# Two transformer blocks with attention, a gated recurrence and feed-forward layers

A Trainium2 kernel in raw Bass, and a series of changes to it. Each change is traced through the code, then its result is given.

The kernel records the steps of two transformer blocks into five Python `Queue` objects, one per engine, and `play` then issues each queue on its own engine. Activations lie in SBUF as eight chunks of 128 features by 1024 tokens, and the operands of the projections are cut into a high and a low part; the matmuls write eight PSUM banks used singly or as pairs. `Buf` keeps the tokens of the last writer and the readers of a buffer, `Ring` hands buffers out in turn, and a token is a semaphore with the count that must be reached. Each `Dma` object owns one semaphore that grows by 16 per transfer, and transfers are started from the sync queue. Where a scope is closed and its SBUF is given to new buffers, `fence()` and the tokens of stores still in flight are waited for.

## The inputs

The reference program's inputs, by name, type and shape:

~~~text
x: float32 [1, 1024, 1024]
p: float32 [1, 1, 1024, 256]
norm_mix: float32 [1, 1024]
w_in: float32 [1, 1024, 4096]
w_pool: float32 [1, 4, 128, 128]
pool_scale: float32 [1, 512]
w_branch_a: float32 [1, 512, 1024]
w_branch_b: float32 [1, 512, 1024]
w_out: float32 [1, 1024, 1024]
norm_ffn: float32 [1, 1024]
w_ffn_gate: float32 [1, 1024, 2816]
w_ffn_up: float32 [1, 1024, 2816]
w_ffn_down: float32 [1, 2816, 1024]
norm_ple: float32 [1, 1024]
w_ple_gate: float32 [1, 1024, 1024]
w_ple_proj: float32 [1, 256, 1024]
norm_final: float32 [1024]
c_2: float32 [1, 1024]
w_ada_2: float32 [1, 1024, 6144]
b_ada_2: float32 [1, 6144]
pre_mix_g_2: float32 [1, 1024]
w_in_2: float32 [1, 1024, 2824]
ml_conv_w_2: float32 [1, 4, 1024]
ml_conv_b_2: float32 [1, 1024]
ml_i_b_2: float32 [1, 4]
ml_f_b_2: float32 [1, 4]
ml_norm_g_2: float32 [1, 4, 128]
attn_sinks_2: float32 [1, 8]
attn_norm_g_2: float32 [1, 512]
w_out_2: float32 [1, 1024, 1024]
post_mix_g_2: float32 [1, 1024]
pre_ffn_g_2: float32 [1, 1024]
w_up_2: float32 [1, 1024, 5632]
ffn_conv_w_2: float32 [1, 3, 5632]
ffn_conv_b_2: float32 [1, 5632]
w_down_2: float32 [1, 2816, 1024]
post_ffn_g_2: float32 [1, 1024]
~~~

## The kernel

This version passes the check below. Parts that the changes do not touch are left out, as marked.

~~~python
from contextlib import ExitStack
import numpy as np
import concourse.bass as bass
from concourse import mybir
F32 = mybir.dt.float32
F32R = mybir.dt.float32r
BF16 = mybir.dt.bfloat16
ACT = mybir.ActivationFunctionType
ALU = mybir.AluOpType
AX = mybir.AxisListType
P = 128
T = 1024
D = 1024
KD = D // P
NB = T // P
HALF = 512
NH = T // HALF
EPS = 1e-6
NEG = -1e30
D_POOL = 512
WINDOWS = (2, 4, 8, 16)
D_SB = 512
SB_DIM = 64
D_FF = 2816
KF = D_FF // P
PLE = 256
ML_H, ML_D = 4, 128
ML_CONV = 4
AT_H, AT_KV, AT_DIM = 8, 2, 64
FFN_CONV = 3
FFN_GROUP = 2
EXACT_FROM = 16.0
VEC = {}
# ... lines 34 to 44 left out
N_VEC = _columns()
CONST = {}
N_CONST = 0
# ... lines 48 to 51 left out
def constants():
    p, j = np.arange(P)[:, None], np.arange(P)[None, :]
    table = np.zeros((P, N_CONST), np.float32)
    def put(name, value):
        table[:, CONST[name]:CONST[name] + value.shape[1]] = value
# ... lines 57 to 76 left out
    rope = np.concatenate([np.tile(cos, (4, 1)), np.tile(sin, (4, 1))], axis=1)
    return table, np.ascontiguousarray(rope)
class Queue:
    def __init__(self, sem):
        self.sem, self.count, self.steps, self.passed = sem, 0, [], {}
    def wait(self, *tokens):
        for t in tokens:
            if t is None:
                continue
            if isinstance(t, list):
                self.wait(*t)
            elif self.passed.get(id(t[0]), 0) < t[1]:
                self.passed[id(t[0])] = t[1]
                self.steps.append(("wait", t[0], t[1]))
    def do(self, step, *tokens):
        self.wait(*tokens)
        self.steps.append(("do", step, None))
    def mark(self, step, *tokens):
        self.wait(*tokens)
        self.count += 1
        self.steps.append(("do", step, (self.sem, 1)))
        return (self.sem, self.count)
    def now(self):
        return (self.sem, self.count) if self.count else None
    def play(self, engine):
        for kind, a, b in self.steps:
            if kind == "wait":
                engine.wait_ge(a, b)
            else:
                made = a(engine)
                if b is not None:
                    made.then_inc(b[0], b[1])
class Buf:
    def __init__(self, ap, busy=None):
        self.ap, self.ready, self.busy = ap, [], list(busy or [])
    def written(self, *tokens):
        self.ready, self.busy = list(tokens), []
    def used(self, *tokens):
        self.busy += tokens
class Ring:
    def __init__(self, bufs):
        self.bufs, self.at = bufs, 0
    def take(self):
        b = self.bufs[self.at % len(self.bufs)]
        self.at += 1
        return b
def two_blocks(nc, io):
    with ExitStack() as ctx:
        def sb_in(scope, name, shape, dt=F32):
            return scope.enter_context(nc.sbuf_tensor(name, shape, dt))
        def sb(name, shape, dt=F32):
            return sb_in(ctx, name, shape, dt)
        def sem(name):
            return ctx.enter_context(nc.semaphore(name))
        sync = Queue(sem("s_sync"))
        act = Queue(sem("s_scalar"))
        dve = Queue(sem("s_vector"))
        pe = Queue(sem("s_tensor"))
        pool = Queue(sem("s_gpsimd"))
        class Dma:
            def __init__(self, name):
                self.sem, self.count = sem(name), 0
            def start(self, queue, out, in_, *tokens):
                queue.wait(*tokens)
                self.count += 16
                queue.steps.append(("do", lambda e: e.dma_start(out, in_), (self.sem, 16)))
                return (self.sem, self.count)
        def fence():
            return [q.now() for q in (act, dve, pe, pool) if q.now()]
        consts = sb("consts", [P, N_CONST])
        vecs = sb("vecs", [P, N_VEC])
# ... lines 148 to 150 left out
        mod = sb("mod", [P, 6 * KD])
        gain = sb("gain", [P, 4 * KD])
        w_raw = sb("w_raw", [P, 2, 1024])
        w_hi = sb("w_hi", [P, 2, 1024], F32R)
# ... lines 155 to 159 left out
        psum_mem = ctx.enter_context(nc.psum_tensor("psum_mem", [P, 8, HALF], F32))
        tmps = Ring([Buf(tmp_mem[:, i, :]) for i in range(2)])
        banks = [Buf(psum_mem[:, b, :]) for b in range(8)]
        class Pair:
            def __init__(self, i):
                self.i = i
                self.ap = psum_mem[:, 2 * i:2 * i + 2, :].rearrange("p a b -> p (a b)")
            @property
            def busy(self):
                return banks[2 * self.i].busy + banks[2 * self.i + 1].busy
            def half(self, n):
                return psum_mem[:, 2 * self.i + n, :]
            def written(self, *tokens):
                for b in (2 * self.i, 2 * self.i + 1):
                    banks[b].written(*tokens)
            @property
            def ready(self):
                return banks[2 * self.i].ready
            def used(self, *tokens):
                for b in (2 * self.i, 2 * self.i + 1):
                    banks[b].used(*tokens)
        pairs = Ring([Pair(i) for i in range(4)])
        def const(name, n=P, rows=P):
            return consts[0:rows, CONST[name]:CONST[name] + n]
        def vec(name, i=0, n=1):
            return vecs[:, VEC[name] + i:VEC[name] + i + n]
        def load(dma, out, in_, *w):
            return dma.start(sync, out, in_, *w)
        def a_act(out, in_, func, *w, bias=0.0, scale=1.0):
            return act.mark(lambda e: e.activation(out, in_, func, bias=bias, scale=scale), *w)
        def a_copy(out, in_, *w):
            return act.mark(lambda e: e.copy(out, in_), *w)
        def v_copy(out, in_, *w):
            return dve.mark(lambda e: e.tensor_copy(out, in_), *w)
        def v_tt(out, a, b, op, *w):
            return dve.mark(lambda e: e.tensor_tensor(out, a, b, op), *w)
        def v_ts(out, a, s1, op0, *w, s2=None, op1=None):
            if op1 is None:
                return dve.mark(lambda e: e.tensor_scalar(out, a, s1, None, op0), *w)
            return dve.mark(lambda e: e.tensor_scalar(out, a, s1, s2, op0, op1), *w)
        def v_stt(out, a, s, b, op0, op1, *w):
            return dve.mark(lambda e: e.scalar_tensor_tensor(out=out, in0=a, scalar=s, in1=b, op0=op0, op1=op1), *w)
        def g_tt(out, a, b, op, *w):
            return pool.mark(lambda e: e.tensor_tensor(out, a, b, op), *w)
        def mm(out, lhsT, rhs, start, stop, *w):
            pe.do(lambda e: e.matmul(out, lhsT, rhs, start=start, stop=stop, skip_group_check=True), *w)
        def mm_mark(out, lhsT, rhs, start, stop, *w):
            return pe.mark(lambda e: e.matmul(out, lhsT, rhs, start=start, stop=stop, skip_group_check=True), *w)
        def transpose(out, in_, *w, rows=P):
            ident = consts[0:rows, CONST["ident"]:CONST["ident"] + rows]
            return pe.mark(lambda e: e.transpose(out, in_, ident), *w)
        def split(hi, lo, src, *w, bias=None):
            if bias is None:
                t_hi = a_copy(hi, src, *w)
                t_lo = v_tt(lo, src, hi.bitcast(F32), ALU.subtract, t_hi)
            else:
                t_hi = a_act(hi, src, ACT.Identity, *w, bias=bias)
                t_lo = v_stt(lo, src, bias, hi.bitcast(F32), ALU.add, ALU.subtract, t_hi)
            return [t_hi, t_lo]
# ... lines 219 to 263 left out
        class Weights:
            def __init__(self):
                self.raw = [Buf(w_raw[:, i, :]) for i in range(2)]
                self.dma = [Dma(f"w_load{i}") for i in range(2)]
                self.hi = [Buf(w_hi[:, i, :]) for i in range(2)]
                self.lo = [Buf(w_lo[:, i, :]) for i in range(2)]
                self.loaded = self.cut = self.taken = 0
# ... lines 271 to 278 left out
            def split(self):
                n, i = self.cut, self.cut % 2
                if n >= len(units):
                    return
                self.load()
                self.cut += 1
                width = units[n][1].shape[-1]
                raw, hi, lo = self.raw[i], self.hi[i], self.lo[i]
                t_hi = a_copy(hi.ap[:, 0:width], raw.ap[:, 0:width], raw.ready, hi.busy)
                t_lo = g_tt(lo.ap[:, 0:width], raw.ap[:, 0:width], hi.ap[:, 0:width].bitcast(F32), ALU.subtract,
                            t_hi, raw.ready, lo.busy)
                raw.used(t_hi, t_lo)
                hi.written(t_hi)
                lo.written(t_lo)
            def take(self, name):
                n, i = self.taken, self.taken % 2
                assert units[n][0] == name, (units[n][0], name)
                self.taken += 1
                while self.cut < self.taken:
                    self.split()
                return self.hi[i], self.lo[i]
            def ahead(self):
                while self.cut < min(self.taken + 1, len(units)):
                    self.split()
# ... lines 303 to 324 left out
        def one(name, rhs, blocks=tuple(range(KD)), unit=None):
            out = pairs.take()
            if unit is None:
                unit = weights.take(name)
                weights.ahead()
            for _ in project_steps(out, unit, blocks, rhs, out.busy):
                pass
            return out, out.ready[0]
        def two(names, rhs):
# ... lines 334 to 345 left out
            return [(out, out.ready[0]) for out in outs]
        dma_const, dma_vec = Dma("dma_const"), Dma("dma_vec")
        t_const = load(dma_const, consts[:, :], io["consts"])
        t_vec = load(dma_vec, vecs[:, :], io["vecs"])
        dma_x = [Dma(f"dma_x{k}") for k in range(KD)]
        out_dma = Dma("dma_out")
        dma_misc = Dma("dma_misc")
        t_ib = v_copy(ident_bf[:, :], const("ident"), t_const)
        t_cb = v_copy(causal_bf[:, :], const("causal_neg"), t_const)
        t_bb = v_copy(band_bf[:, :], const("band_neg", 2 * P), t_const)
        for q in (pe, act, dve, pool):
            q.wait(t_const, t_vec)
        pe.wait(t_ib, t_cb, t_bb)
        h_busy = [[] for _ in range(KD)]
        h_ready = [[] for _ in range(KD)]
        def h_rhs(ks=range(KD)):
            return [(h_hi[:, k, :], h_lo[:, k, :], h_ready[k]) for k in ks]
        def h_used(mark):
            for k in range(KD):
                h_busy[k].append(mark)
        class SquareSum:
            def __init__(self, row):
                self.row, self.n, self.total = row, 0, None
            def add(self, ap, ready, scale=1.0):
                row = self.row
                self.n += 1
                if self.n == 1:
                    self.total = t_sq = a_act(row.ap, ap, ACT.Square, ready, row.busy, scale=scale)
                else:
                    t = tmps.take()
                    t_sq = a_act(t.ap, ap, ACT.Square, ready, t.busy, scale=scale)
                    add = v_tt if self.n >= KD - 1 else g_tt
                    self.total = add(row.ap, row.ap, t.ap, ALU.add, self.total, t_sq)
                    t.written(t_sq)
                    t.used(self.total)
                return t_sq
            def inverse(self, eps=None, total=None):
                row, total = self.row, total or self.total
                out = pairs.take()
                mark = None
                for half in range(NH):
                    cols = slice(half * HALF, (half + 1) * HALF)
                    mark = mm_mark(out.half(half), const("ones"), row.ap[:, cols], True, True, total, out.busy)
                out.written(mark)
                t_std = a_act(row.ap, out.ap, ACT.Sqrt, mark, bias=eps or eps_col[:, 0:1], scale=1.0 / D)
                out.used(t_std)
                t_inv = dve.mark(lambda e: e.reciprocal(row.ap, row.ap), t_std)
                row.written(t_inv)
        eps_col = sb("eps_col", [P, 2])
        t_eps = [dve.mark(lambda e: e.memset(eps_col[:, 0:1], EPS)),
                 dve.mark(lambda e: e.memset(eps_col[:, 1:2], EPS * EPS))]
        act.wait(t_eps)
        def scaled_to_h(k, c, g):
            t_hi = a_act(h_hi[:, k, :], c.ap, ACT.Copy, c.ready, h_busy[k], scale=g)
            t_lo = v_stt(h_lo[:, k, :], c.ap, g, h_hi[:, k, :].bitcast(F32), ALU.mult, ALU.subtract, t_hi,
                         h_busy[k])
            c.used(t_hi, t_lo)
            h_ready[k], h_busy[k] = [t_hi, t_lo], []
        def unscale(out, ps, *w, factor=1.0, rows=slice(0, P)):
# ... lines 405 to 409 left out
            return t
        def normed_to_h(chunks, row, gains, shifts):
            for k, c in enumerate(chunks):
                t = tmps.take()
                t_h = v_stt(t.ap, c.ap, gains(k), row.ap, ALU.mult, ALU.mult, c.ready, row.ready, t.busy)
                c.used(t_h)
                t.written(t_h)
                made = split(h_hi[:, k, :], h_lo[:, k, :], t.ap, t_h, h_busy[k], bias=shifts(k))
                t.used(*made)
                h_ready[k], h_busy[k] = made, []
# ... lines 420 to 427 left out
        def finish(chunks):
            for k, c in enumerate(chunks):
                t = out_dma.start(sync, io["out"][k], c.ap, c.ready)
            sync.wait(t)
# ... lines 432 to 446 left out
        free = fence()
        act.wait(free)
        dve.wait(free)
        pool.wait(free)
        pads = [[Buf(sb_in(attn, f"q_pad{i}{par}", [P, T])[:, :]) for par in range(2)] for i in range(2)]
        k_feat = [Buf(sb_in(attn, f"k_feat{i}", [P, T])[:, :]) for i in range(2)]
        v_tok = [Buf(sb_in(attn, f"v_tok{i}", [P, T])[:, :]) for i in range(2)]
        pad_zero = []
        for side in pads:
            for par in range(2):
                other = slice(64, 128) if par == 0 else slice(0, 64)
                pad_zero.append(dve.mark((lambda o: lambda e: e.memset(o, 0.0))(side[par].ap[other, :])))
        pe.wait(pad_zero)
        proj_pair = Pair(3)
        def head_rows(par):
            return slice(64 * par, 64 * par + 64)
# ... lines 463 to 470 left out
        def take_k(j, ps, mark):
            k = k_feat[j % 2]
            t = unscale(k.ap, ps, mark, k.busy)
            ps.used(t)
            k.written(t)
# ... lines 476 to 560 left out
        def weigh(tile):
            n, z = tile["at"][5], tile["z"]
            a_t = tile["a"] = a_ring.take()
            t = a_act(a_t.ap[:, 0:n], z.ap[:, 0:n], ACT.Exp, z.ready, a_t.busy)
            z.used(t)
            a_t.written(t)
# ... lines 567 to 619 left out
        PAD = 16
# ... lines 621 to 706 left out
        merged_to_h(KD - 1)
        outer.close()
        free = fence()
        resident = ExitStack()
        x = load_x(resident, "x_block1", io["x"], free)
        total = SquareSum(norm_row)
        for m in range(KD):
            ps, mark = one("w_out", h_rhs())
            h_used(mark)
            t = v_tt(x[m].ap, x[m].ap, ps.ap, ALU.add, mark, x[m].ready)
            ps.used(t)
            x[m].written(t)
            x[m].used(total.add(x[m].ap, t))
        for k in range(KD):
            scaled_to_h(k, x[k], vec("norm_ffn", k))
        def feed_forward(names, activate, add, start):
            with ExitStack() as s:
                hid_hi = [sb_in(s, f"hid_hi_{names[0]}{i}", [P, FFN_GROUP, T], F32R) for i in range(2)]
                hid_lo = [sb_in(s, f"hid_lo_{names[0]}{i}", [P, FFN_GROUP, T], F32R) for i in range(2)]
                free = fence()
                act.wait(free)
                dve.wait(free)
                ready = [[None] * FFN_GROUP for _ in range(2)]
                busy = [[], []]
                for g in range(n_groups + 1):
                    if g < n_groups:
                        side = g % 2
                        for i in range(FFN_GROUP):
                            t = activate(g * FFN_GROUP + i, start if g + i == 0 else None)
                            made = split(hid_hi[side][:, i, :], hid_lo[side][:, i, :], t.ap, t.ready, busy[side])
                            t.used(*made)
                            ready[side][i] = made
                    if g > 0:
                        side = (g - 1) % 2
                        rhs = [(hid_hi[side][:, i, :], hid_lo[side][:, i, :], ready[side][i])
                               for i in range(FFN_GROUP)]
                        for half in range(2):
                            unit = weights.take("w_down")
                            weights.ahead()
                            for mi in range(4):
                                m = 4 * half + mi
                                ps, mark = one("w_down", rhs, tuple(mi * FFN_GROUP + i for i in range(FFN_GROUP)), unit)
                                add(g - 1, m, ps, mark)
                        busy[side] = [mark]
# ... lines 751 to 831 left out
        def park(chunks, ks=range(KD)):
            done = []
            for k in ks:
                c = chunks[k]
                t = dma_x[k].start(sync, io["x_park"][k], c.ap, c.ready)
                c.used(t)
                done.append(t)
            return done
        parked = []
        ple_total = SquareSum(norm_row)
        feed_forward(("a",), gated_chunk_and_more, add_to_x, total.inverse)
        for _ in modulation:
            pass
        ada.close()
        t = v_stt(gain[:, 0:KD], mod[:, KD:2 * KD], 1.0, vec("pre_mix_g", 0, KD), ALU.add, ALU.mult, mod_ready)
        t = [v_tt(gain[:, 0:KD], gain[:, 0:KD], vec("norm_final", 0, KD), ALU.mult, t),
             v_tt(gain[:, KD:2 * KD], mod[:, 2 * KD:3 * KD], vec("post_mix_g", 0, KD), ALU.mult),
             v_stt(gain[:, 2 * KD:3 * KD], mod[:, 4 * KD:5 * KD], 1.0, vec("pre_ffn_g", 0, KD), ALU.add, ALU.mult),
             v_tt(gain[:, 3 * KD:4 * KD], mod[:, 5 * KD:6 * KD], vec("post_ffn_g", 0, KD), ALU.mult)]
        act.wait(t, mod_ready)
        dve.wait(t)
        free = fence()
        dve.wait(free)
        act.wait(free)
        pool.wait(free)
        row2 = Buf(sb_in(ple, "norm_row2", [P, T])[:, :])
        plain_row = Buf(sb_in(ple, "plain_row", [P, T])[:, :])
        final_total, next_total = SquareSum(plain_row), SquareSum(row2)
        emb = [Buf(sb_in(ple, f"emb{i}", [P, T])[:, :]) for i in range(4)]
        for m in range(KD):
            if m % 4 == 0:
                unit = weights.take("w_pp")
                weights.ahead()
                for mi in range(4):
                    ps, mark = one("w_pp", rhs_p, (2 * mi, 2 * mi + 1), unit)
                    t = a_copy(emb[mi].ap, ps.ap, mark, emb[mi].busy)
                    ps.used(t)
                    emb[mi].written(t)
# ... lines 870 to 873 left out
            s = tmps.take()
            t = unscale(s.ap, ps, mark, s.busy)
            ps.used(t)
            t = a_act(s.ap, s.ap, ACT.Sigmoid, t)
            t = v_tt(s.ap, s.ap, emb[m % 4].ap, ALU.mult, t, emb[m % 4].ready)
            emb[m % 4].used(t)
            t2 = v_tt(x[m].ap, x[m].ap, s.ap, ALU.add, t, x[m].ready, x[m].busy)
            s.written(t)
            s.used(t2)
            x[m].written(t2)
            x[m].used(final_total.add(x[m].ap, t2), next_total.add(x[m].ap, t2, vec("norm_final", m)))
            parked += park(x, [m])
        t = v_stt(row2.ap, plain_row.ap, EPS, row2.ap, ALU.mult, ALU.add, final_total.total, next_total.total)
        plain_row.busy = [t]
        next_total.inverse(eps=eps_col[:, 1:2], total=t)
        normed_to_h(x, row2, lambda k: gain[:, k:k + 1], lambda k: mod[:, k:k + 1])
        first_at = two(("w_qk_at", "w_qk_at"), h_rhs())
        row_dma = Dma("row_dma")
        parked.append(row_dma.start(sync, io["row_park"], plain_row.ap, final_total.total))
        ple.close()
        resident.close()
        free = fence() + parked
        for q in (act, dve, pool):
            q.wait(free)
        ml = ExitStack()
# ... lines 899 to 903 left out
        gates_raw = sb_in(ml, "gates_raw", [36, T])
        t_ones = pool.mark(lambda e: e.memset(v_ml[:, :, :, ML_D:W1], 1.0))
        v_ml_ready = [t_ones]
        at = ExitStack()
# ... lines 908 to 911 left out
        rope_mem = sb_in(turn, "rope_mem", [P, 2 * T])
        dma_rope = Dma("dma_rope")
        t_rope = load(dma_rope, rope_mem[:, :], io["rope"], free)
        rope_in = Ring([Buf(sb_in(turn, f"rope_in{i}", [P, T])[:, :]) for i in range(2)])
# ... lines 916 to 972 left out
        def value_and_gate_steps():
            for s in range(8, 17):
# ... lines 975 to 980 left out
                if s < 12:
                    yield from turn_steps(ps, mark, ps, lambda ap, m: v_ml_ready.append(
                        a_copy(v_ml[:, :, s - 8, 0:ML_D], ap, m)) or v_ml_ready[-1])
                elif s < 16:
                    t = a_copy(sig_o[s - 12].ap, ps.ap, mark)
                    ps.used(t)
                    sig_o[s - 12].written(t)
                else:
                    t = a_copy(gates_raw[:, :], ps.ap[0:36, :], mark)
                    ps.used(t)
                    gates_raw_ready.append(t)
        gates_raw_ready = []
        filler = value_and_gate_steps()
        at_scale = AT_DIM ** -0.5
        free = fence()
        for q in (act, dve):
            q.wait(free)
        HG = AT_H // AT_KV
        prob = [[Buf(sb_in(at, f"prob{i}{h}", [P, 2 * P])[:, :]) for h in range(HG)] for i in range(2)]
        prob_t = Ring([Buf(sb_in(at, f"prob_t{i}", [P, 4 * P])[:, :]) for i in range(2)])
        o_tok = Ring([Buf(sb_in(at, f"o_tok{i}", [P, D_SB])[:, :]) for i in range(2)])
        o_out = Ring([Buf(sb_in(at, f"o_out{i}", [P, 4, P])[:, :, :]) for i in range(2)])
        sq_tok = Buf(sb_in(at, "sq_tok", [P, D_SB])[:, :])
        small_mem = sb_in(at, "at_small", [P, 2, 6, AT_H])
        smalls = [Buf(small_mem[:, i]) for i in range(2)]
        pt_banks, o_bank, turn_bank = Ring([banks[2], banks[3]]), banks[4], banks[5]
        o_dma = [Dma(f"o_dma{i}") for i in range(2)]
        o_parked = []
        def attend_scores(n, g):
            first = P if n == 0 else 0
            k0, width = (n - 1) * P + first, 2 * P - first
            sm = smalls[n % 2]
            hs = slice(g * HG, (g + 1) * HG)
            row_max, neg_max, row_sum, sink_e = (sm.ap[:, i, hs] for i in range(4))
            ts = []
            for hh in range(HG):
                h = g * HG + hh
                bank, off = banks[hh // 2], (hh % 2) * 2 * P
                pad = k_pad[g][h % 2]
                s_ap = bank.ap[:, off:off + width]
                mm(s_ap, q_at[h // 2].ap[:, n * P:(n + 1) * P], pad.ap[:, k0:k0 + width], True, False,
                   q_at[h // 2].ready, pad.ready, bank.busy if hh % 2 == 0 else None)
                mark = mm_mark(s_ap, ident_bf[:, :], band_bf[:, first:2 * P], False, True)
                if hh % 2:
                    bank.written(mark)
                    s3 = bank.ap.rearrange("p (a c) -> p a c", a=2)[:, :, 0:width]
                    t = dve.mark((lambda o, i: lambda e: e.tensor_reduce(o, i, AX.X, ALU.max))(
                        row_max[:, hh - 1:hh + 1], s3), mark, sm.busy)
                    bank.ready = [t]
                    ts.append(t)
            sinks = vec("sinks", g * HG, HG)
            t = v_stt(neg_max, row_max, at_scale, sinks, ALU.mult, ALU.max, ts)
            t_sk = v_tt(sink_e, sinks, neg_max, ALU.subtract, t)
            t_m = v_ts(neg_max, neg_max, -1.0, ALU.mult, t, t_sk)
            t_sk = a_act(sink_e, sink_e, ACT.Exp, t_sk)
            exps = [t_sk]
            for hh in range(HG):
                bank, off, pr = banks[hh // 2], (hh % 2) * 2 * P, prob[g][hh]
                t = act.mark((lambda o, i, b, a: lambda e: e.activation(o, i, ACT.Exp, bias=b, scale=at_scale,
                                                                         accum_out=a))(
                    pr.ap[:, 0:width], bank.ap[:, off:off + width], neg_max[:, hh:hh + 1], row_sum[:, hh:hh + 1]),
                    bank.ready, t_m, pr.busy)
                bank.used(t)
                pr.written(t)
                exps.append(t)
            return exps
# ... lines 1047 to 1074 left out
        def attend_norm(n, mark, exps):
# ... lines 1076 to 1082 left out
            o_bank.used(t_o)
            t = act.mark(lambda e: e.activation(sq_tok.ap, o.ap, ACT.Square, accum_out=ssq[:, 0:1]),
                         t_o, sq_tok.ready)
            sq_tok.written(t)
            t = a_act(ssq[:, 1:2], ssq[:, 0:1], ACT.Ln, t, bias=eps_col[:, 0:1], scale=1.0 / D_SB)
            t = a_act(ssq[:, 2:3], ssq[:, 1:2], ACT.Exp, t, scale=-0.5)
            t = v_ts(o.ap, o.ap, ssq[:, 2:3], ALU.mult, t)
            sm.busy = [t]
            o.written(t)
            return o
        def attend_out(n, o):
            out = o_out.take()
            for j in range(4):
                mark = transpose(turn_bank.ap[:, j * P:(j + 1) * P], o.ap[:, j * P:(j + 1) * P], o.ready,
                                 turn_bank.busy)
            o.used(mark)
            turn_bank.written(mark)
            ts = []
            for j in range(4):
                ts.append(v_ts(out.ap[:, j, :], turn_bank.ap[:, j * P:(j + 1) * P], vec("attn_norm_g", j),
                               ALU.mult, mark, out.busy))
            turn_bank.used(*ts)
            t = o_dma[n % 2].start(sync, io["o_park"].rearrange("j p t -> p j t")[:, :, n * P:(n + 1) * P], out.ap, ts)
            out.written(*ts)
            out.used(t)
            o_parked.append(t)
        act.do(lambda e: e.preload_act_table_set("natural_log_exp_and_others"))
        steps = [(n, g) for n in range(NB) for g in range(AT_KV)]
        exps = attend_scores(*steps[0])
        normed, waiting = None, []
        for i, (n, g) in enumerate(steps):
            waiting = (waiting if g else []) + exps
            next(filler, None)
            next(filler, None)
            mark = attend_mix(n, g)
            if i + 1 < len(steps):
                exps = attend_scores(*steps[i + 1])
            if g == AT_KV - 1:
                if normed:
                    attend_out(*normed)
                normed = (n, attend_norm(n, mark, waiting))
            next(filler, None)
            if i % 2:
                next(filler, None)
        attend_out(*normed)
        for _ in filler:
            pass
        at.close()
        free = fence() + o_parked[-2:]
        for q in (act, dve, pool):
            q.wait(free)
        q_ml = [Buf(sb_in(ml, f"q_ml{i}", [P, T])[:, :]) for i in range(ML_H)]
        k_ml = [Buf(sb_in(ml, f"k_ml{i}", [P, T])[:, :]) for i in range(ML_H)]
        conv = ExitStack()
        CP = ML_CONV - 1
        conv_in = Ring([Buf(sb_in(conv, f"conv_in{i}", [P, CP + T])[:, :]) for i in range(2)])
        for b in conv_in.bufs:
            b.zero = dve.mark((lambda o: lambda e: e.memset(o, 0.0))(b.ap[:, 0:CP]))
        def conv_taps(src, dst, taps, weight, bias, *w):
            t = v_ts(dst.ap, src.ap[:, 0:T], weight(0), ALU.mult, *w, s2=bias, op1=ALU.add)
            for i in range(1, taps):
                t = v_stt(dst.ap, src.ap[:, i:i + T], weight(i), dst.ap, ALU.mult, ALU.add, t)
            return t
# ... lines 1146 to 1150 left out
        def gate_steps():
            F = slice(32, 36)
# ... lines 1153 to 1155 left out
            t = v_ts(gate_e[F, :], gates_raw[F, :], EXACT_FROM, ALU.min, t_f)
            act.do(lambda e: e.preload_act_table_set("natural_log_exp_and_others"))
            t = a_act(gate_e[F, :], gate_e[F, :], ACT.Exp, t)
            t = a_act(gate_e[F, :], gate_e[F, :], ACT.Ln, t, bias=1.0)
# ... lines 1160 to 1167 left out
            I, NF, B, G, CM, M, W, X = (g_mem[:, i, :] for i in range(8))
# ... lines 1169 to 1179 left out
            yield
            t0 = dve.mark(lambda e: e.memset(m_mem[:, 16:17], 0.0))
            t = dve.mark(lambda e: e.tensor_tensor_scan(m_mem[:, 17:25], m_mem[:, 0:8], m_mem[:, 8:16], 0.0,
                                                        ALU.max, ALU.add), t, t0)
            dma_g.start(sync, io["chunk_m"][0], m_mem[:, 16:24], t)
            t = dma_g.start(sync, io["chunk_m"][1], m_mem[:, 17:25])
            yield
            dma_g.start(sync, g_small[:, 2:3], io["chunk_m"][0].rearrange("h (c o) -> (h c) o", o=1), t)
            t = dma_g.start(sync, g_small[:, 3:4], io["chunk_m"][1].rearrange("h (c o) -> (h c) o", o=1))
            yield
            m_old, m_new, end_b, shift_c, dec = (g_small[:, i:i + 1] for i in (2, 3, 1, 4, 5))
            t_M = v_ts(M, CM, m_old, ALU.max, t)
            t_m_dram = Dma("dma_m_rows").start(sync, io["m_rows"], M, t_M)
            t_w = a_act(W, M, ACT.Exp, t_M, bias=m_old, scale=-1.0)
            t = v_tt(NF, B, M, ALU.add, t_M)
            t_nm = a_act(NF, NF, ACT.Exp, t, scale=-1.0)
            t = v_tt(shift_c, end_b, m_new, ALU.subtract, t_M)
            t_ws = a_act(I, G, ACT.Exp, t, bias=shift_c)
            t_d = a_act(dec, shift_c, ACT.Exp, t, bias=m_old)
            t = dma_g.start(sync, io["decay_row"].rearrange("(r o) -> r o", o=1), dec, t_d)
            yield
            t_dec = dma_g.start(sync, decay[:, :], io["decay_row"].partition_broadcast(P), t)
            out = pairs.take()
            for i, (row, tok) in enumerate(((G, t_cm), (W, t_w), (NF, t_nm), (I, t_ws))):
                mark = transpose(out.ap[:, 32 * i:32 * i + 32], row, tok, out.busy, rows=32)
            out.written(mark)
            t_cols = v_copy(gate_cols[:, :, :].rearrange("p a b -> p (a b)"), out.ap[:, 0:128], mark)
            out.used(t_cols)
            gate_tokens.extend([t_m_dram, t_dec, t_cols])
        gating = gate_steps()
        for s in range(8):
            ps, mark = one("w_ml", h_rhs())
            h_used(mark)
            src, acc_ = conv_in.take(), tmps.take()
            t = a_copy(src.ap[:, CP:], ps.ap, mark, src.busy)
            ps.used(t)
            next(gating, None)
# ... lines 1217 to 1219 left out
            src.used(t1)
            out = q_ml[s] if s < 4 else k_ml[s - 4]
            t = a_act(out.ap, acc_.ap, ACT.Silu, t1)
            acc_.written(t1)
            acc_.used(t)
            out.written(t)
        for _ in gating:
            pass
        for b in sig_o:
            b.written(a_act(b.ap, b.ap, ACT.Sigmoid, b.ready))
        for j in range(4):
            t = tmps.take()
            t_in = o_dma[j % 2].start(sync, t.ap, io["o_park"][j], t.busy, o_parked[-2:])
            made = split(h_hi[:, 4 + j, :], h_lo[:, 4 + j, :], t.ap, t_in, h_busy[4 + j])
            t.written(t_in)
            t.used(*made)
            h_ready[4 + j], h_busy[4 + j] = made, []
        conv.close()
        free = fence() + gate_tokens
        for q in (act, dve, pool):
            q.wait(free)
        state = Buf(sb_in(ml, "state", [P, ML_H, W1])[:, :, :])
        state.written(pool.mark(lambda e: e.memset(state.ap, 0.0)))
        def ring(name, shape, n=2):
            return Ring([Buf(sb_in(ml, f"{name}{i}", shape)[tuple(slice(None) for _ in shape)]) for i in range(n)])
# ... lines 1245 to 1251 left out
        sml_ring = ring("ml_small", [P, 4, ML_H])
        d_dma = [Dma(f"d_dma{i}") for i in range(2)]
        s_bank, tr_bank = banks[0], banks[7]
        k_scale = ML_D ** -0.5
        later = const("later_neg").unsqueeze(1).to_broadcast([P, ML_H, P])
        m_rows = io["m_rows"].rearrange("(h c) t -> c h t", c=NB)
        act.do(lambda e: e.preload_act_table_set("natural_log_exp_and_others"))
        def chunk_cols(kind, c, n):
            v = gate_cols[:, kind, :].rearrange("p (h c) -> p h c", c=NB)[:, :, c:c + 1]
            return v if n == 1 else v.to_broadcast([P, ML_H, n])
        def tokens_of(c):
            return slice(c * P, (c + 1) * P)
# ... lines 1264 to 1342 left out
            def as3(a):
                return a.unsqueeze(2)
# ... lines 1345 to 1395 left out
        for k in range(ML_H):
            h_ready[k], h_busy[k] = h_parts[k], []
        def normed_sum(y, x, g0, total, done):
            total.inverse()
            for k in range(KD):
                t = tmps.take()
                t1 = v_stt(t.ap, y[k].ap, gain[:, g0 + k:g0 + k + 1], norm_row.ap, ALU.mult, ALU.mult,
                           y[k].ready, norm_row.ready, t.busy)
                norm_row.used(t1)
                add = g_tt if k % 3 == 2 else v_tt
                t2 = add(x[k].ap, x[k].ap, t.ap, ALU.add, t1, x[k].ready, x[k].busy)
                t.written(t1)
                t.used(t2)
                x[k].written(t2)
                done(k)
        ys = ExitStack()
        free = fence()
        for q in (act, dve, pool):
            q.wait(free)
        y_mem = sb_in(ys, "y_mem", [P, KD, T])
        y = [Buf(y_mem[:, k, :]) for k in range(KD)]
        xs = ExitStack()
        next_row = Buf(sb_in(xs, "next_row", [P, T])[:, :])
        x = load_x(xs, "x_mid", io["x_park"], free + parked)
        plain_row = Buf(sb_in(xs, "plain_row_back", [P, T])[:, :])
        t_row = row_dma.start(sync, plain_row.ap, io["row_park"], free, parked)
        total = SquareSum(norm_row)
        order = (4, 5, 6, 7, 0, 1, 2, 3)
        for m in range(KD):
            ps, mark = one("w_out2", h_rhs(order), order)
            h_used(mark)
            t = a_copy(y[m].ap, ps.ap, mark)
            ps.used(t)
            y[m].written(t)
            y[m].used(total.add(y[m].ap, t))
            if m == 0:
                SquareSum(plain_row).inverse(total=t_row)
            t = v_stt(x[m].ap, x[m].ap, vec("norm_final", m), plain_row.ap, ALU.mult, ALU.mult,
                      x[m].ready, plain_row.ready)
            x[m].written(t)
        next_total = SquareSum(next_row)
        normed_sum(y, x, KD, total, lambda k: x[k].used(next_total.add(x[k].ap, x[k].ready)))
        next_total.inverse()
        normed_to_h(x, next_row, lambda k: gain[:, 2 * KD + k:2 * KD + k + 1],
                    lambda k: mod[:, 3 * KD + k:3 * KD + k + 1])
        first_ffn = two(("w_gate2", "w_up2"), h_rhs())
        parked = park(x)
        xs.close()
        ff = ExitStack()
        free = fence() + parked
        act.wait(free)
        dve.wait(free)
        FP = FFN_CONV - 1
        conv_in = Ring([Buf(sb_in(ff, f"ffn_conv_in{i}", [P, FP + T])[:, :]) for i in range(2)])
        val = Ring([Buf(sb_in(ff, "ffn_value", [P, T])[:, :])])
        for b in conv_in.bufs:
            b.zero = dve.mark((lambda o: lambda e: e.memset(o, 0.0))(b.ap[:, 0:FP]))
        def convolved_chunk(i, start):
            outs = []
            for n, (name, c, ring_) in enumerate((("w_gate2", i, tmps), ("w_up2", KF + i, val))):
                ps, mark = first_ffn[n] if i == 0 else one(name, h_rhs())
                h_used(mark)
                src, dst = conv_in.take(), ring_.take()
                t = a_copy(src.ap[:, FP:], ps.ap, mark, src.busy)
                ps.used(t)
                t1 = conv_taps(src, dst, FFN_CONV, lambda j: vec("ffn_conv_w", 2 * KF * j + c), vec("ffn_conv_b", c),
# ... lines 1462 to 1474 left out
        def add_to_y(g, m, ps, mark):
            if g == 0:
                t = a_copy(y[m].ap, ps.ap, mark, y[m].busy, y[m].ready)
            else:
                t = v_tt(y[m].ap, y[m].ap, ps.ap, ALU.add, mark, y[m].ready)
            ps.used(t)
            y[m].written(t)
            if g == n_groups - 1:
                y[m].used(total.add(y[m].ap, t))
        total = SquareSum(norm_row)
        feed_forward(("b",), convolved_chunk, add_to_y, None)
        ff.close()
        xs = ExitStack()
        x = load_x(xs, "x_last", io["x_park"], fence() + parked)
        done = []
        normed_sum(y, x, 3 * KD, total,
                   lambda k: done.append(out_dma.start(sync, io["out"][k], x[k].ap, x[k].ready)))
        sync.wait(done[-1])
        xs.close()
        ys.close()
        return play(nc, sync, act, dve, pe, pool)
def play(nc, sync, act, dve, pe, pool):
    with nc.Block() as block:
        @block.sync
        def _(e):
            sync.play(e)
        @block.scalar
        def _(e):
            act.play(e)
        @block.vector
        def _(e):
            dve.play(e)
        @block.tensor
        def _(e):
            pe.play(e)
        @block.gpsimd
        def _(e):
            pool.play(e)
def stripes(w, first=0, last=None, k=KD, m=1):
    w = w[:, first:last]
    kk, mm_ = w.shape[0] // (P * k), w.shape[1] // (P * m)
    w = w.reshape(kk, k, P, mm_, m, P).transpose(0, 3, 2, 4, 1, 5)
    return np.ascontiguousarray(w.reshape(kk * mm_, P, m * k * P))
def columns(v):
    return v.reshape(-1, P).T
# ... lines 1520 to 1545 left out
    def put(name, value, rows=P):
        vecs[0:rows, VEC[name]:VEC[name] + value.shape[1]] = value
# ... lines 1548 to 1550 left out
                      ("attn_norm_g", "attn_norm_g_2"), ("post_mix_g", "post_mix_g_2"),
                      ("pre_ffn_g", "pre_ffn_g_2"), ("ffn_conv_w", "ffn_conv_w_2"), ("ffn_conv_b", "ffn_conv_b_2"),
                      ("post_ffn_g", "post_ffn_g_2"), ("b_ada", "b_ada_2"), ("c", "c_2")):
        put(name, columns(a[key].reshape(-1)))
    vecs[0:4, VEC["gate_b"]] = a["ml_i_b_2"][0]
    vecs[32:36, VEC["gate_b"]] = a["ml_f_b_2"][0]
    put("sinks", np.broadcast_to(a["attn_sinks_2"], (P, AT_H)))
    out["vecs"] = vecs
    out["consts"], out["rope"] = constants()
    return out
SCRATCH = {"row_park": (P, T), "o_park": (4, P, T), "x_park": (KD, P, T), "gate_i": (4, T), "gate_f": (4, T), "chunk_end": (2, 32), "chunk_m": (2, 4, 8),
           "m_rows": (32, P), "decay_row": (32,)}
def build(nc, arrays):
    io = {}
    for name, v in arrays.items():
        io[name] = nc.dram_tensor(f"in_{name}", v.shape, F32, kind="ExternalInput").ap()
    for name, shape in SCRATCH.items():
        io[name] = nc.dram_tensor(name, shape, F32, kind="Internal").ap()
    io["out"] = nc.dram_tensor("out_dram", (KD, P, T), F32, kind="ExternalOutput").ap()
    two_blocks(nc, io)
def kernel(**inputs):
    import concourse.bacc as bacc
    from concourse.bass_utils import run_bass_kernel_spmd
    nc = bacc.Bacc("TRN2", target_bir_lowering=False, num_devices=1)
    arrays = layout({k: np.asarray(v) for k, v in inputs.items()})
    build(nc, arrays)
    r = run_bass_kernel_spmd(nc, [{f"in_{k}": v for k, v in arrays.items()}], core_ids=[0])
    return np.ascontiguousarray(r.results[0]["out_dram"].reshape(D, T).T)[None]
~~~

## The check

Each version is built for the chip and then run in the instruction-level simulator with its race detector on. The run must end, and the outputs must be finite and agree with the reference within bounds. A version can fail by a data race (a PSUM bank conflict among them), a semaphore race, a deadlock, NaN or inf, wrong values, a read of memory that it has not written, or a refusal by the build. The simulator fills memory that was never written with NaN and refuses most reads of bytes that still belong to an earlier tile.

## Change 1, to the kernel above

This one passes the check and is taken as given; a later change starts from it.

~~~diff
--- before.py
+++ after.py
@@ -1560,7 +1560,7 @@
     return out
 SCRATCH = {"row_park": (P, T), "o_park": (4, P, T), "x_park": (KD, P, T), "gate_i": (4, T), "gate_f": (4, T), "chunk_end": (2, 32), "chunk_m": (2, 4, 8),
            "m_rows": (32, P), "decay_row": (32,)}
-def build(nc, arrays):
+def build(nc, arrays, **kw):
     io = {}
     for name, v in arrays.items():
         io[name] = nc.dram_tensor(f"in_{name}", v.shape, F32, kind="ExternalInput").ap()
~~~

## Change 2, to the kernel above

This one passes the check and is taken as given; a later change starts from it.

~~~diff
--- before.py
+++ after.py
@@ -120,7 +120,7 @@
         b = self.bufs[self.at % len(self.bufs)]
         self.at += 1
         return b
-def two_blocks(nc, io):
+def two_blocks(nc, io, stages=99):
     with ExitStack() as ctx:
         def sb_in(scope, name, shape, dt=F32):
             return scope.enter_context(nc.sbuf_tensor(name, shape, dt))
~~~

## Change 3, on top of change 2

This one passes the check and is taken as given; some later changes start from it.

~~~diff
--- before.py
+++ after.py
@@ -717,6 +717,10 @@
             ps.used(t)
             x[m].written(t)
             x[m].used(total.add(x[m].ap, t))
+        if stages == 1:
+            finish(x)
+            resident.close()
+            return play(nc, sync, act, dve, pe, pool)
         for k in range(KD):
             scaled_to_h(k, x[k], vec("norm_ffn", k))
         def feed_forward(names, activate, add, start):
@@ -850,6 +854,10 @@
              v_tt(gain[:, 3 * KD:4 * KD], mod[:, 5 * KD:6 * KD], vec("post_ffn_g", 0, KD), ALU.mult)]
         act.wait(t, mod_ready)
         dve.wait(t)
+        if stages == 2:
+            finish(x)
+            resident.close()
+            return play(nc, sync, act, dve, pe, pool)
         free = fence()
         dve.wait(free)
         act.wait(free)
@@ -883,6 +891,11 @@
             x[m].written(t2)
             x[m].used(final_total.add(x[m].ap, t2), next_total.add(x[m].ap, t2, vec("norm_final", m)))
             parked += park(x, [m])
+        if stages == 3:
+            finish(x)
+            ple.close()
+            resident.close()
+            return play(nc, sync, act, dve, pe, pool)
         t = v_stt(row2.ap, plain_row.ap, EPS, row2.ap, ALU.mult, ALU.add, final_total.total, next_total.total)
         plain_row.busy = [t]
         next_total.inverse(eps=eps_col[:, 1:2], total=t)
@@ -1560,14 +1573,14 @@
     return out
 SCRATCH = {"row_park": (P, T), "o_park": (4, P, T), "x_park": (KD, P, T), "gate_i": (4, T), "gate_f": (4, T), "chunk_end": (2, 32), "chunk_m": (2, 4, 8),
            "m_rows": (32, P), "decay_row": (32,)}
-def build(nc, arrays):
+def build(nc, arrays, **kw):
     io = {}
     for name, v in arrays.items():
         io[name] = nc.dram_tensor(f"in_{name}", v.shape, F32, kind="ExternalInput").ap()
     for name, shape in SCRATCH.items():
         io[name] = nc.dram_tensor(name, shape, F32, kind="Internal").ap()
     io["out"] = nc.dram_tensor("out_dram", (KD, P, T), F32, kind="ExternalOutput").ap()
-    two_blocks(nc, io)
+    two_blocks(nc, io, **kw)
 def kernel(**inputs):
     import concourse.bacc as bacc
     from concourse.bass_utils import run_bass_kernel_spmd
~~~

## Change 4, on top of change 3

~~~diff
--- before.py
+++ after.py
@@ -1448,6 +1448,11 @@
             x[m].written(t)
         next_total = SquareSum(next_row)
         normed_sum(y, x, KD, total, lambda k: x[k].used(next_total.add(x[k].ap, x[k].ready)))
+        if stages == 5:
+            finish(x)
+            xs.close()
+            ys.close()
+            return play(nc, sync, act, dve, pe, pool)
         next_total.inverse()
         normed_to_h(x, next_row, lambda k: gain[:, 2 * KD + k:2 * KD + k + 1],
                     lambda k: mod[:, 3 * KD + k:3 * KD + k + 1])
@@ -1502,7 +1507,7 @@
         done = []
         normed_sum(y, x, 3 * KD, total,
                    lambda k: done.append(out_dma.start(sync, io["out"][k], x[k].ap, x[k].ready)))
-        sync.wait(done[-1])
+        sync.wait(done)
         xs.close()
         ys.close()
         return play(nc, sync, act, dve, pe, pool)
~~~

The change adds an early exit for `stages == 5` and makes the final wait of `sync` cover every token in `done` instead of the last one. Two things are to be checked: whether each value of the `out_dma` semaphore that `sync` now waits for can be reached only by the stores it stands for, and whether the default `stages` leaves the recorded steps before that wait unchanged.

Each call `out_dma.start(sync, io["out"][k], x[k].ap, x[k].ready)` adds 16 to `self.count`, so `done` holds eight tokens, 16 through 128, on one semaphore. `Queue.wait` unpacks the list and records eight rising waits on `sync`, all behind the eighth store. Each store waits only for `x[k].ready`, a compute token, so later stores are issued while earlier ones may be in flight.

The Trainium skill's DMA page states that each engine posts its own +1 as its data lands. The first 16 arrivals can be a mixture from several stores, so the wait for 16 may be met by the first store or with increments of the last. That is a semaphore race. A chip would not be harmed: the last wait needs 8 × 16 = 128, and `sync` does nothing between the waits.

`stages` defaults to 99 in the version it starts from, so `if stages == 5` is false and its lines record nothing. The steps before the wait stay as they were.

Verdict: it fails with a semaphore race.

Result: the version failed with a semaphore race.

~~~text
SemaphoreRace: SP (I-1056) waits for semaphore $117 dma_out >= 16, which can be met by SP (I-1037) (incremented it to 16) and also by SP (I-1051) (incremented it to 128): on hardware the wait may pass after either.
~~~

## Change 5, on top of change 1

~~~diff
--- before.py
+++ after.py
@@ -120,7 +120,7 @@
         b = self.bufs[self.at % len(self.bufs)]
         self.at += 1
         return b
-def two_blocks(nc, io):
+def two_blocks(nc, io, stages=99):
     with ExitStack() as ctx:
         def sb_in(scope, name, shape, dt=F32):
             return scope.enter_context(nc.sbuf_tensor(name, shape, dt))
@@ -1004,7 +1004,7 @@
         small_mem = sb_in(at, "at_small", [P, 2, 6, AT_H])
         smalls = [Buf(small_mem[:, i]) for i in range(2)]
         pt_banks, o_bank, turn_bank = Ring([banks[2], banks[3]]), banks[4], banks[5]
-        o_dma = [Dma(f"o_dma{i}") for i in range(2)]
+        o_dma = Dma("o_dma")
         o_parked = []
         def attend_scores(n, g):
             first = P if n == 0 else 0
@@ -1102,7 +1102,7 @@
                 ts.append(v_ts(out.ap[:, j, :], turn_bank.ap[:, j * P:(j + 1) * P], vec("attn_norm_g", j),
                                ALU.mult, mark, out.busy))
             turn_bank.used(*ts)
-            t = o_dma[n % 2].start(sync, io["o_park"].rearrange("j p t -> p j t")[:, :, n * P:(n + 1) * P], out.ap, ts)
+            t = o_dma.start(sync, io["o_park"].rearrange("j p t -> p j t")[:, :, n * P:(n + 1) * P], out.ap, ts)
             out.written(*ts)
             out.used(t)
             o_parked.append(t)
@@ -1128,7 +1128,7 @@
         for _ in filler:
             pass
         at.close()
-        free = fence() + o_parked[-2:]
+        free = fence() + o_parked[-1:]
         for q in (act, dve, pool):
             q.wait(free)
         q_ml = [Buf(sb_in(ml, f"q_ml{i}", [P, T])[:, :]) for i in range(ML_H)]
@@ -1189,7 +1189,7 @@
             yield
             m_old, m_new, end_b, shift_c, dec = (g_small[:, i:i + 1] for i in (2, 3, 1, 4, 5))
             t_M = v_ts(M, CM, m_old, ALU.max, t)
-            t_m_dram = Dma("dma_m_rows").start(sync, io["m_rows"], M, t_M)
+            t_m_dram = dma_g.start(sync, io["m_rows"], M, t_M)
             t_w = a_act(W, M, ACT.Exp, t_M, bias=m_old, scale=-1.0)
             t = v_tt(NF, B, M, ALU.add, t_M)
             t_nm = a_act(NF, NF, ACT.Exp, t, scale=-1.0)
@@ -1229,7 +1229,7 @@
             b.written(a_act(b.ap, b.ap, ACT.Sigmoid, b.ready))
         for j in range(4):
             t = tmps.take()
-            t_in = o_dma[j % 2].start(sync, t.ap, io["o_park"][j], t.busy, o_parked[-2:])
+            t_in = o_dma.start(sync, t.ap, io["o_park"][j], t.busy, o_parked[-1:])
             made = split(h_hi[:, 4 + j, :], h_lo[:, 4 + j, :], t.ap, t_in, h_busy[4 + j])
             t.written(t_in)
             t.used(*made)
@@ -1435,6 +1435,11 @@
             x[m].written(t)
         next_total = SquareSum(next_row)
         normed_sum(y, x, KD, total, lambda k: x[k].used(next_total.add(x[k].ap, x[k].ready)))
+        if stages == 5:
+            finish(x)
+            xs.close()
+            ys.close()
+            return play(nc, sync, act, dve, pe, pool)
         next_total.inverse()
         normed_to_h(x, next_row, lambda k: gain[:, 2 * KD + k:2 * KD + k + 1],
                     lambda k: mod[:, 3 * KD + k:3 * KD + k + 1])
@@ -1489,7 +1494,7 @@
         done = []
         normed_sum(y, x, 3 * KD, total,
                    lambda k: done.append(out_dma.start(sync, io["out"][k], x[k].ap, x[k].ready)))
-        sync.wait(done[-1])
+        sync.wait(done)
         xs.close()
         ys.close()
         return play(nc, sync, act, dve, pe, pool)
@@ -1567,7 +1572,7 @@
     for name, shape in SCRATCH.items():
         io[name] = nc.dram_tensor(name, shape, F32, kind="Internal").ap()
     io["out"] = nc.dram_tensor("out_dram", (KD, P, T), F32, kind="ExternalOutput").ap()
-    two_blocks(nc, io)
+    two_blocks(nc, io, **kw)
 def kernel(**inputs):
     import concourse.bacc as bacc
     from concourse.bass_utils import run_bass_kernel_spmd
~~~

The change puts all `o_park` transfers on one `o_dma` semaphore, moves the `m_rows` store to `dma_g`, waits for all of `done`, and adds `stages`. Two things are to be checked: whether each value waited for on `o_dma`, `dma_g` and `out_dma` can be reached only by the transfers it stands for, and whether `o_parked[-1:]` covers every `o_park` store before its source is reused or its data read.

`o_out` has two buffers, and store n of `attend_out` now takes the single `o_dma` to 16 × (n + 1). `attend_out` for block 7 reuses the buffer of store 5, so its `v_ts` waits on `out.busy` for 6 × 16 = 96. Store 6 carries the same semaphore on to 112 and waits only for its own `ts`, behind which stands a wait for store 4. Stores 5 and 6 can be in flight together.

By the Trainium skill's DMA page, 16 engines add 1 each and finish independently. From 80, eight engines that finish both stores give 96 while the other eight still owe store 5. `v_ts` may then overwrite a buffer still being read, on a chip too.

The first three `t_in` waits and `sync.wait(done)` share the fault, but stand behind the attention loop. `o_parked[-1:]` itself holds: 128 needs all eight stores, and `sync` waits for it before any load adds to `o_dma`.

Verdict: it fails with a semaphore race.

Result: the version failed with a semaphore race.

~~~text
SemaphoreRace: DVE (I-5518) waits for semaphore $124 o_dma >= 96, which can be met by SP (I-680) (incremented it to 96) and also by SP (I-685) (incremented it to 112): on hardware the wait may pass after either.
~~~

## Change 6, on top of change 3

~~~diff
--- before.py
+++ after.py
@@ -1141,7 +1141,7 @@
         for _ in filler:
             pass
         at.close()
-        free = fence() + o_parked[-2:]
+        free = fence() + o_parked[-1:]
         for q in (act, dve, pool):
             q.wait(free)
         q_ml = [Buf(sb_in(ml, f"q_ml{i}", [P, T])[:, :]) for i in range(ML_H)]
@@ -1448,6 +1448,11 @@
             x[m].written(t)
         next_total = SquareSum(next_row)
         normed_sum(y, x, KD, total, lambda k: x[k].used(next_total.add(x[k].ap, x[k].ready)))
+        if stages == 5:
+            finish(x)
+            xs.close()
+            ys.close()
+            return play(nc, sync, act, dve, pe, pool)
         next_total.inverse()
         normed_to_h(x, next_row, lambda k: gain[:, 2 * KD + k:2 * KD + k + 1],
                     lambda k: mod[:, 3 * KD + k:3 * KD + k + 1])
~~~

The change shortens the wait after `at.close()` from `o_parked[-2:]` to `o_parked[-1:]` and adds an early exit for `stages == 5`. Two things are to be checked: whether the stores from both `o_out` buffers are complete before `act`, `dve` or `pool` writes the memory that `at` released, and whether the later loads from `o_park` wait for the last store on each `o_dma` semaphore.

`o_out` hands out two buffers in turn and store n runs on `o_dma[n % 2]`. The last two tokens are store 6, `o_dma[0]` at 64, and store 7, `o_dma[1]` at 64; `o_parked[-1:]` names only store 7. Both are issued from `sync`, store 6 first, and both have 128 as the outermost size in SBUF and DRAM, so each uses all 16 engines. The Trainium skill's DMA page states that an engine's semaphore increment lands only after every earlier write from that engine, across its queues. Before store 7 `o_dma[1]` reaches at most 48, so 64 needs one increment from each engine, and store 6's share on each has landed by then. Both buffers are read out before `act`, `dve` or `pool` passes `free`.

The load `t_in` still waits on `sync` for `o_parked[-2:]`, 64 on each semaphore, which is four stores of 16. `o_park` is complete before it is read back.

`stages` is 99 by default, so `if stages == 5` records nothing.

Verdict: it passes the check.

Result: the version passed the check.

## Change 7, to the kernel above

~~~diff
--- before.py
+++ after.py
@@ -1424,10 +1424,11 @@
         for m in range(KD):
             ps, mark = one("w_out2", h_rhs(order), order)
             h_used(mark)
-            t = a_copy(y[m].ap, ps.ap, mark)
-            ps.used(t)
+            t_sq = total.add(ps.ap, mark)
+            t = act.mark((lambda o, i, g: lambda e: e.activation(o, i, ACT.Copy, scale=g))(
+                y[m].ap, ps.ap, gain[:, KD + m:KD + m + 1]), mark)
+            ps.used(t_sq, t)
             y[m].written(t)
-            y[m].used(total.add(y[m].ap, t))
             if m == 0:
                 SquareSum(plain_row).inverse(total=t_row)
             t = v_stt(x[m].ap, x[m].ap, vec("norm_final", m), plain_row.ap, ALU.mult, ALU.mult,
~~~

The change squares the `w_out2` result straight from PSUM and scales it by a `gain` column as it is copied into `y[m]`. Two things are to be checked: whether each `y[m]` is multiplied by its `gain` column exactly once before `normed_sum` adds it to `x[m]`, and whether the `ps` pair stays held until both its square and its copy have read it.

In the `w_out2` loop the new activation writes `y[m].ap` as `ps.ap` times `scale=g`, with `g` bound to `gain[:, KD + m:KD + m + 1]`. `normed_sum(y, x, KD, total, ...)` is untouched: with `g0` equal to `KD`, which is 8, its `v_stt` multiplies `y[k].ap` by `gain[:, g0 + k:g0 + k + 1]` and by `norm_row.ap`. Both lines name column 8 + k for chunk k. The square sum is taken from `ps.ap`, without the gain, so `norm_row` does not divide the extra factor out. Each term added to `x[k]` carries the gain squared, in all eight chunks.

`total.add(ps.ap, mark)` returns `t_sq`, the token of the Square activation, and `t` is the token of the scaled copy. `ps.used(t_sq, t)` puts both on both banks of the pair, and the next taker is given them through `out.busy`. The pair is held long enough.

The values of `x` differ wherever a gain is neither 0 nor 1, and the output is computed from them.

Verdict: it gives wrong values.

Result: the version gave wrong values.

~~~text
output 0 (1, 1024, 1024): relative error 3.360e+00 (under 2e-2 is asked for); farthest at (0, 66, 455): 410.233642578125 for -49.81922149658203
~~~
